# A change to a kernel

A Trainium2 kernel in raw Bass. Each change is traced through the code before it is run; then its result is given, and at the end why.

## The inputs

From the reference program:

~~~python
D_MODEL = 2048
BATCH = 1
SEQ = 512
DEPTH = 1
GRID_W = 64
CTX_LEN = 256
EPS = 1e-6
A_HEADS = 8
A_DK = 128
A_DV = 128
A_W = A_HEADS * A_DV
A_CONV = 5
A_CHUNK = 64
B_HEADS = 8
B_KV = 2
B_HD = 128
B_W = B_HEADS * B_HD
Q_BLOCK = 128
ROPE_THETA = 10000.0
CONV_CH = 2 * A_HEADS * A_DK + A_W
IN_COLS = 2 * A_HEADS * A_DK + 2 * A_W + 4 * A_HEADS + 2 * B_W + 2 * B_KV * B_HD + 2 * D_MODEL
kernel_name = 'hybrid_gdn_gqa_dit_block'
_drawn_inputs = setup_inputs
def setup_inputs(seed: int = 0) -> dict:
    key = jax.random.key(seed)
    ks = jax.random.split(key, 18)
    f32 = jnp.float32
    nrm = lambda k, shape, s: jax.random.normal(k, shape, f32) * s
    dt = jnp.exp(jax.random.uniform(ks[9], (DEPTH, 2, A_HEADS), f32,
                                    minval=float(np.log(1e-3)), maxval=float(np.log(1e-1))))
    return {
        'x': nrm(ks[0], (BATCH, SEQ, D_MODEL), 1.0),
        'c': nrm(ks[1], (BATCH, D_MODEL), 1.0),
        'ctx': nrm(ks[2], (BATCH, CTX_LEN, D_MODEL), 1.0),
        'c_ctx': nrm(ks[3], (D_MODEL,), 1.0),
        'w_mod': nrm(ks[4], (DEPTH, D_MODEL, 3 * D_MODEL), 0.5 * D_MODEL ** -0.5),
        'b_mod': nrm(ks[5], (DEPTH, 3 * D_MODEL), 0.01),
        'norm_w': 1.0 + nrm(ks[6], (DEPTH, D_MODEL), 0.02),
        'w_in': nrm(ks[7], (DEPTH, D_MODEL, IN_COLS), D_MODEL ** -0.5),
        'conv_w': nrm(ks[8], (DEPTH, A_CONV, CONV_CH), A_CONV ** -0.5),
        'a_log': jnp.log(jax.random.uniform(ks[10], (DEPTH, 2, A_HEADS), f32, minval=1.0, maxval=16.0)),
        'dt_bias': dt + jnp.log(-jnp.expm1(-dt)),
        'a_norm_w': 1.0 + nrm(ks[11], (DEPTH, A_DV), 0.02),
        'q_norm_w': 1.0 + nrm(ks[12], (DEPTH, B_HD), 0.02),
        'k_norm_w': 1.0 + nrm(ks[13], (DEPTH, B_HD), 0.02),
        'w_proj_a': nrm(ks[14], (DEPTH, A_W, D_MODEL), A_W ** -0.5),
        'w_proj_b': nrm(ks[15], (DEPTH, B_W, D_MODEL), B_W ** -0.5),
        'w_out': nrm(ks[16], (DEPTH, D_MODEL, D_MODEL), D_MODEL ** -0.5),
    }
def setup_inputs(seed=0):
    import zlib
    import numpy as np
    out = dict(_drawn_inputs(seed))
    spreads = {}
    factors = {'ctx': 5.595,
     'c_ctx': 4.62,
     'b_mod': 8.0,
     'norm_w': 8.0,
     'a_log': 2.847,
     'a_norm_w': 8.0,
     'q_norm_w': 8.0,
     'k_norm_w': 8.0}
    for name, (base, spread) in spreads.items():
        noise = np.random.default_rng([zlib.crc32(name.encode()), seed]).standard_normal(out[name].shape)
        drawn = base * np.exp(spread * noise) if base else spread * noise
        out[name] = __import__('jax').numpy.asarray(drawn.astype(out[name].dtype))
    for name, factor in factors.items():
        out[name] = (out[name] * factor).astype(out[name].dtype)
    return out
~~~

## The kernel

This version passes the check below. Parts that the changes do not touch are left out, as marked.

~~~python
from contextlib import ExitStack
import numpy as np
import concourse.bass as bass
from concourse import mybir
P = 128
DM = 2048
SEQ = 512
CTX = 256
TOK = SEQ + CTX
HEADS = 8
CONV = 5
KV = 2
HD = 128
KT = DM // P
LT = SEQ // P
CT = CTX // P
NT = LT + CT
# ... lines 18 to 25 left out
NCONST = SEL + 8
def shape_constants():
# ... lines 28 to 37 left out
    tok = np.arange(SEQ)
# ... lines 39 to 80 left out
        at = [n for n, p in enumerate(pieces) if p["g"] == gi]
# ... lines 82 to 85 left out
def scan_plan():
    at, end = {}, 0
# ... lines 88 to 102 left out
    for step in range(NT):
        for half in range(2):
            lat, last = step >= CT, step == NT - 1
# ... lines 106 to 121 left out
def build(nc, x, c, ctx, c_ctx, w_mod, b_mod, norm_w, w_in, conv_w, a_log, dt_bias, a_norm_w, q_norm_w,
# ... lines 123 to 125 left out
    GROUPS, PIECES = projection_plan()
# ... lines 127 to 134 left out
    PAS = [gi for gi, g in enumerate(GROUPS) if g["kind"] == "pa"]
    G_BKV = G_AB + 1
    GATES = [gi for gi, g in enumerate(GROUPS) if g["kind"] == "gate"]
    BQS = [gi for gi, g in enumerate(GROUPS) if g["kind"] == "bq"]
    OUTS = [gi for gi, g in enumerate(GROUPS) if g["kind"] == "out"]
    N_GATE0 = GROUPS[GATES[0]]["first"]
    N_BQ0 = GROUPS[BQS[0]]["first"]
    N_PA0 = GROUPS[PAS[0]]["first"]
# ... lines 143 to 177 left out
    A_CONST, A_SMALL, A_RING = 0, 6688, 11104
    A_MASKS = 4 * NCONST
    A_X64 = A_MASKS + 1024
    assert A_X64 + 1024 <= A_SMALL
    A_H = A_RING + 24576
    A_C = A_H + 65536
    A_G = A_C + 32768
    A_T = A_G + 65536
    def at(name, shape, off, dt=f32):
        return nc.alloc_sbuf_tensor_at(name, shape, dt, offset=base + off)
    consts = at("consts", [P, NCONST], A_CONST)
    tri_r = [at(f"triangle{d}", [P, P], A_MASKS + 512 * d, f32r) for d in (0, 1)]
# ... lines 190 to 221 left out
    h_hi = at("h_hi", [P, KT, SEQ], A_H, f32r)
    h_lo = at("h_lo", [P, KT, SEQ], A_H + 32768, f32r)
    A_MODS = [A_H + 24576, A_H + 28672, A_H + 57344, A_H + 61440, A_C + 12288, A_C + 28672]
    raw_mod = [at(f"w_raw_mod{i}", [P, 1024], a) for i, a in enumerate(A_MODS)]
    RING_MOD = len(raw_mod)
    hc_hi = at("hc_hi", [P, KT, CTX], A_C, f32r)
    hc_lo = at("hc_lo", [P, KT, CTX], A_C + 16384, f32r)
    xnT = at("xnT", [P, KT, TOK], A_G)
    A_X = [A_G + 49152, A_G + 57344, A_H + 8192, A_H + 16384, A_H + 40960, A_H + 49152]
    xt = [at(f"x_rows{t}", [P, DM], a) for t, a in enumerate(A_X)]
    junk = at("junk", [P, DM], A_T)
    rows = at("rows", [97, P], A_T + 8192)
    crows = at("conv_rows", [120, P], A_T + 8704)
    modv = at("mod_vec", [P, 2, KT, 2], A_T + 9216)
    mrow = at("mod_rows", [P, 512], A_T + 9728)
    G_Q, G_K, G_V, G_O = A_G, A_G + 16384, A_G + 32768, A_G + 49152
    qT = at("qT", [P, HEADS, SEQ], G_Q)
    kTl = at("kT_latent", [P, HEADS, SEQ], G_K)
    vl = at("v_latent", [P, LT, 1024], G_V)
    kTc = at("kT_context", [P, HEADS, CTX], G_O)
    vc = at("v_context", [P, CT, 1024], G_O + 8192)
    RAWW = 776
    rawc = [at(f"conv_in{i}", [P, RAWW], A_T + 4 * RAWW * i) for i in range(2)]
    ab_c = at("ab_columns", [P, TOK], A_T)
    acc = [at(f"conv_acc{i}", [P, 772], A_T + 8 * RAWW + 3104 * i) for i in range(2)]
    ab_t = [at(f"logit_tmp{i}", [P, NT * 16], A_T + 8 * RAWW + 384 * i) for i in range(5)]
    kvst = [at(f"kv_stage{i}", [P, 512], A_T + 2048 * i) for i in range(NT)]
    LL = at("L", [P, 2, 4, P], A_C)
    AT = at("scoresT", [P, 2, 4, P], A_C + 4096)
    KR = at("k_rows", [P, 2, 4, P], A_C + 8192)
    GMH = [at(f"decay_rhs_hi{d}", [P, 4, P], A_C + 12288 + 2048 * d, f32r) for d in (0, 1)]
    GML = [at(f"decay_rhs_lo{d}", [P, 4, P], A_C + 16384 + 2048 * d, f32r) for d in (0, 1)]
    DD = [at(f"decay{d}", [P, 4, P], A_C + 20480 + 2048 * d) for d in (0, 1)]
    DIAG = at("L_diagonal", [P, 2, 4, 32], A_C + 24576)
    UPPER = at("L_upper", [P, 4, 32], A_C + 25600)
    YY, RR, ZZ = ([at(f"{n}{d}", [P, 4, P], A_C + 12288 + 4096 * o + 2048 * d) for d in (0, 1)]
                  for o, n in enumerate(("invT", "resid", "zval")))
    XC = [at(f"inv32{d}", [P, 4, 32], A_C + 24576 + 512 * d) for d in (0, 1)]
    YC = [at(f"inv32T{d}", [P, 4, 32], A_C + 25600 + 512 * d) for d in (0, 1)]
    PM = at("couple", [P, 4, 64], A_C + 26624)
    BL = at("inv_blocks", [P, 32, 32], A_C + 27648)
    OUTER = at("inv_outer", [P, 256], A_C + 31744)
    g_hi = at("g_hi", [P, NT * 16], A_T + 12288, f32r)
    g_lo = at("g_lo", [P, NT * 16], A_T + 12672, f32r)
    X64 = at("inv64", [P, 4, 64], A_X64)
    SS = at("states", [P, 2, HEADS, P], A_T)
    gst = [at(f"gate_stage{i}", [P, 512], A_T + 8192 + 2048 * i) for i in range(2)]
    o_acc = at("o_acc", [P, LT, 1024], G_O)
    bqr = at("bq_rows", [P, LT, 1024], A_C)
    kvr = at("kv_rows", [P, NT, 512], A_C + 16384)
    raw_modg = [at(f"w_raw_modg{i}", [P, 1024], A_C + 4096 * (i + 1)) for i in range(2)]
    gsum = [at(f"gate_sum{i}", [P, 512], (A_C + 12288, A_C + 14336, G_V + 10240, G_V + 12288)[i]) for i in range(4)]
    gsum_all = at("gate_sums", [P, DM], A_H + 22528)
    pa_gate = [at(f"pa_gates{i}", [P, 512], A_H + 53248 + 2048 * i) for i in range(2)]
    pa_out = [at(f"pa_stage{i}", [P, 512], A_H + 57344 + 2048 * i) for i in range(2)]
    sqj = at("square_out", [P, P], A_T + 12288)
# ... lines 278 to 287 stand in the diff
    probs = [at(f"probs{i}", [P, TOK], A_H + 47104 + 3072 * i) for i in range(2)]
    cs = at("cos_sin", [P, LT, 128], G_V)
    qtab = at("q_tab", [P, LT, 256], G_V + 2048)
    ktab = at("k_tab", [P, LT, 256], G_V + 6144)
    btmp = at("b_tmp", [P, 512], A_H + 63488)
    rt = [at(f"rope{i}", [P, 8, 64], A_T + 2048 * i) for i in range(4)]
    zst = [at(f"z_stage{i}", [P, 512], A_C + 28672 + 2048 * i) for i in range(2)]
    a_hi = at("a_hi", [P, 8, SEQ], A_G, f32r)
    a_lo = at("a_lo", [P, 8, SEQ], A_G + 16384, f32r)
    b_hi = at("b_hi", [P, 8, SEQ], A_G + 32768, f32r)
    b_lo = at("b_lo", [P, 8, SEQ], A_G + 49152, f32r)
    m_hi = at("m_hi", [P, KT, SEQ], A_H, f32r)
    m_lo = at("m_lo", [P, KT, SEQ], A_H + 32768, f32r)
    gsig = [at(f"gates{i}", [P, 2, 512], A_C + 4096 * i) for i in range(4)]
    mtmp = [at(f"m_tmp{i}", [P, 512], A_T + 2048 * i) for i in range(4)]
    grow = at("gate_rows", [P, DM], A_C + 16384)
    xr = at("x_again", [P, LT, DM], A_G)
    ost = [at(f"out_stage{i}", [P, 512], A_G + 40960 + 2048 * i) for i in range(4)]
    gate_scr = nc.dram_tensor("gate_scratch", [48, P, SEQ], f32, kind="Internal").ap()
# ... lines 307 to 313 left out
    with ExitStack() as stack:
        PS = stack.enter_context(nc.psum_tensor("psum", [P, 8 * 512], f32))
        sems = {}
        def S(name):
            if name not in sems:
                sems[name] = stack.enter_context(nc.semaphore(name))
            return sems[name]
        def bank(b, n=512, off=0):
            return PS[:, b * 512 + off:b * 512 + off + n]
        def bank4(b, w=128):
            return PS[:, b * 512:b * 512 + 4 * w].rearrange("p (u n) -> p u n", u=4)
        def other32(b):
            return PS[:, b * 512 + 128:b * 512 + 256].rearrange("p (u n) -> p u n", u=4)
        ident = consts[:, IDENT:IDENT + P]
# ... lines 328 to 352 left out
        def accs_free_needed(eng, gi):
            g = GROUPS[gi]
            if g["kind"] == "mod" and gi >= 2:
                eng.wait_ge(S("mod_evac"), gi - 1)
            if g["kind"] == "conv" and gi - G_CONV0 >= 2:
                eng.wait_ge(S("conv_raw"), 2 * (gi - G_CONV0 - 1))
            if g["kind"] == "ab":
                eng.wait_ge(S("v_evac"), 8)
            if g["kind"] == "bkv":
                eng.wait_ge(S("conv_raw"), 24)
            if g["kind"] == "gate":
                k = GATES.index(gi)
                if k < 2:
                    eng.wait_ge(S("kv_evac"), 2 * k + 2)
                else:
                    eng.wait_ge(S("gate_evac"), 2 * (k - 1))
                if k >= GATES_FIRST:
                    eng.wait_ge(S("bq_evac"), LT)
            if g["kind"] == "bq":
                k = BQS.index(gi)
                if k == 0:
                    eng.wait_ge(S("gate_evac"), 2 * GATES_FIRST - 2)
                else:
                    eng.wait_ge(S("a_tmp"), HEADS)
# ... lines 377 to 383 stand in the diff
                if g["j"] < 2:
                    eng.wait_ge(S("exp_done"), 31 + g["j"])
                elif g["j"] < 4:
                    eng.wait_ge(S("grow_evac"), 2 * (g["j"] - 1))
                else:
                    eng.wait_ge(S("m_psum"), 2 * (g["j"] - 3))
            if g["kind"] == "out":
                k = g["j"]
                if k < 2:
                    eng.wait_ge(S("m_psum"), 12 + 4 * k)
                else:
                    eng.wait_ge(S("out_psum"), 4 * (k - 1))
        block = stack.enter_context(nc.Block())
        @block.sync
        def _(sp):
            def load_unit(p):
                pr = PAIRS[p]
                for d in (0, 1):
# ... lines 402 to 405 left out
                    dst = (XC, YC)[d][d]
                    sp.dma_start(dst[:], block_out[pr["items"][d], 4 * d:4 * d + 4].rearrange("u p j -> p u j")).then_inc(
# ... lines 408 to 494 left out
        def _(pool):
# ... lines 496 to 575 left out
            for t in range(NT):
                pool.dma_start(kvr[:, t, :], kv_scr[t]).then_inc(S("kv_in"), 16)
            for i in range(2):
                pool.wait_ge(S(f"gate_spill{i}"), 16 * HEADS)
            def z_load(k):
                if k >= 2:
                    if k - 2 < HEADS:
                        pool.wait_ge(S("a_tmp"), k - 1)
                    else:
                        pool.wait_ge(S("b_tmp"), k - 1 - HEADS)
# ... lines 586 to 620 left out
            for i in range(2):
                pool.wait_ge(S(f"gate_spill{i}"), 16 * len(GATES))
            pool.wait_ge(S("w_used"), N_PA0)
# ... lines 624 to 635 left out
            pool.wait_ge(S("qt_ready"), HEADS)
# ... lines 637 to 650 left out
        def _(act):
# ... lines 652 to 656 left out
            def hi_part(n):
# ... lines 658 to 664 left out
                act.activation(part(whi[i % 2], p), part(place, p), ACT.Copy).then_inc(S("w_hi"), 1)
# ... lines 666 to 673 left out
            def x_columns(t):
                for q4 in range(4):
                    n = 4 * t + q4
                    act.wait_ge(S("xt_ready"), n + 1)
                    act.activation(xnT[:, 4 * q4:4 * q4 + 4, t * P:(t + 1) * P], bank4(n % 4), ACT.Copy).then_inc(
                        S("xt_evac"), 1)
            def h_hi_parts(j):
                for k in range(4 * j, 4 * j + 4):
                    act.wait_ge(S("h_ready"), k + 1)
                    act.activation(h_hi[:, k, :], xnT[:, k, 0:SEQ], ACT.Copy)
                    act.activation(hc_hi[:, k, :], xnT[:, k, SEQ:TOK], ACT.Copy).then_inc(S("h_hi"), 1)
            def conv_raw(ci):
# ... lines 686 to 693 left out
                lat = act.activation(rawc[ci % 2][:, 2:2 + SEQ], bank(b0 + it["j"]), ACT.Copy)
                if it["what"] == "q":
                    lat.then_inc(S("conv_raw"), 1)
                else:
                    act.activation(rawc[ci % 2][:, 518:774], bank(b0 + 2, 256, 256 * it["j"]), ACT.Copy).then_inc(
                        S("conv_raw"), 1)
            def conv_silu(ci):
# ... lines 701 to 707 left out
                dst = qT if it["what"] == "q" else kTl
                ln(act.activation(dst[:, h, :], a[:, 0:SEQ], ACT.Silu))
# ... lines 710 to 712 left out
                act.activation(a[:, 0:SEQ], dst[:, h, :], ACT.Square).then_inc(S("item_ready"), 1)
            def prepare(slot):
                k, u = slot["kind"], UNITS[slot["item"]]
                i = u["i"]
                if k == "kt":
# ... lines 718 to 720 left out
                    for d in (0, 1):
                        for w in range(4):
                            h = 4 * u["half"] + w
                            ins = act.activation(KR[:, d, w, :], bank4(7)[:, w, :], ACT.Copy,
                                                 scale=DEC[:, u["tile"] * 2 + d, 1, h:h + 1])
                    ins.then_inc(S("k_rows"), 1)
                elif k == "decay":
                    for d in (0, 1):
# ... lines 729 to 733 left out
                        act.activation(DD[d][:], bank4(4 + 2 * d), ACT.Exp).then_inc(S("decay"), 1)
                elif k == "at":
                    for d in (0, 1):
# ... lines 737 to 739 left out
                        act.activation(AT[:, d], bank4(4 + 2 * d), ACT.Copy).then_inc(S("scoresT"), 1)
            def diagonal_blocks(p):
                for d in (0, 1):
# ... lines 743 to 747 left out
                    for q in range(4):
                        act.activation(YY[d][32 * q:32 * q + 32, :, 32 * q:32 * q + 32], YC[d][32 * q:32 * q + 32],
                                       ACT.Copy)
                    for q in (2 * d, 2 * d + 1):
                        c = 32 * (q % 2)
                        ins = act.activation(X64[32 * q:32 * q + 32, :, c:c + 32], XC[d][32 * q:32 * q + 32], ACT.Copy)
                    ins.then_inc(S("diag"), 1)
            def scan(slot):
# ... lines 756 to 758 left out
                for d in (0, 1):
                    ps = bank4(4 + 2 * d + slot["i"] % 2)
                    done = S(f"gd{d}")
                    if k == "correct6":
                        act.wait_ge(S(f"gy{d}"), slot["pair"] + 1)
                        for u in range(4):
                            col = unit_col(d, pr["tiles"][d], 4 * pr["half"] + u)
                            ins = act.activation(YY[d][:, u, :], YY[d][:, u, :], ACT.Copy, scale=betar[:, col:col + 1])
                        ins.then_inc(done, 1)
                    elif k == "z":
                        act.wait_ge(S(f"gp{d}"), slot["i"] + 1)
                        act.activation(ZZ[d][:], ps, ACT.Copy).then_inc(done, 1)
            def bq_rows(j):
# ... lines 772 to 774 left out
                for t in range(LT):
                    act.activation(bqr[:, t, 512 * j:512 * j + 512], bank(4 * j + t), ACT.Copy).then_inc(S("bq_evac"), 1)
            spills = [0]
            def gate_rows(n, j):
# ... lines 779 to 788 left out
                if k >= 2:
                    act.wait_ge(S(f"gate_spill{k % 2}"), 16 * (k // 2))
                act.activation(gst[k % 2][:], bank(2 * (GATES.index(pg) % 2) + j),
                               ACT.Silu if row < 16 else ACT.Sigmoid).then_inc(S("gate_evac"), 1)
                act.wait_ge(S("gate_evac"), k + 1)
                act.dma_start(gate_scr[row], gst[k % 2][:]).then_inc(S(f"gate_spill{k % 2}"), 16)
# ... lines 795 to 799 left out
            def q_squares(j, *tiles):
                act.wait_ge(S("bq_evac"), 4 * (j + 1))
                for t in tiles:
                    for h in range(4):
                        square(16 * j + 4 * t + h, bqr[:, t, (4 * j + h) * P:(4 * j + h + 1) * P])
# ... lines 805 to 814 left out
            for n in range(N_PA0):
                if n == N_GATE0:
                    act.wait_ge(S("conv_done"), 24)
                    act.wait_ge(S("prep"), 4)
                    for t in range(NT):
# ... lines 820 to 823 left out
                        act.activation(kvst[t][:], bank(t), ACT.Copy).then_inc(S("kv_evac"), 1)
# ... lines 825 to 834 left out
                for gi, g in enumerate(MODS):
                    if n == g["last"] + 1:
# ... lines 837 to 839 left out
                        act.activation(mrow[:], bank(6 + gi % 2), ACT.Copy).then_inc(S("mod_rows"), 1)
# ... lines 841 to 857 left out
                if r == 11:
                    act.wait_ge(S("kv_in"), 16 * NT)
                    for t in range(NT):
                        for kv in range(KV):
                            square(32 + 2 * t + kv, kvr[:, t, kv * P:(kv + 1) * P])
                    qk_std(1, 32, 44)
                if 7 <= r < 11:
                    for h in (2 * (r - 7), 2 * (r - 7) + 1):
                        act.wait_ge(S("a_tmp"), h + 1)
                        act.activation(a_hi[:, h, :], atmp[h % 2][:], ACT.Copy).then_inc(S("a_hi"), 1)
# ... lines 868 to 880 left out
                if n == GROUPS[G_BKV]["first"] + 4:
                    act.wait_ge(S("w_used"), GROUPS[G_AB]["last"] + 1)
                    act.wait_ge(S("conv_done"), 24)
                    act.activation(ab_c[:, 0:SEQ], bank(6), ACT.Copy)
                    act.activation(ab_c[:, SEQ:TOK], bank(7, 256, 256), ACT.Copy).then_inc(S("ab_cols"), 1)
# ... lines 886 to 898 left out
                if n == GROUPS[G_BKV]["first"] + 6:
                    act.wait_ge(S("cum"), 1)
                    act.activation(DEC[:].rearrange("p a b c -> p (a b c)"), bank(6, NT * 2 * 24), ACT.Exp).then_inc(
                        S("prep_act"), 1)
                if n == N_GATE0:
                    for t in range(NT):
                        act.wait_ge(S("kv_evac"), t + 1)
                        act.dma_start(kv_scr[t], kvst[t][:]).then_inc(S("kv_spill"), 16)
                for q in range(4):
                    for s in slots_at(n, q):
                        if "item" in s:
                            prepare(s)
                        else:
                            scan(s)
                    if q in (0, 2):
                        gate_rows(n, q // 2)
# ... lines 915 to 933 stand in the diff
                    act.wait_ge(S("pt_ready"), i - 1)
                act.activation(probs[i % 2][:], PS[:, (i % 2) * 1024:(i % 2) * 1024 + TOK], ACT.Exp,
                               bias=nmax[:, i:i + 1], scale=HD ** -0.5, accum_out=rsum[:, i:i + 1]).then_inc(
                    S("exp_done"), 1)
            att_exp(0)
            for i in range(32):
# ... lines 940 to 946 stand in the diff
                if qt == 0 and h >= 1:
                    act.wait_ge(S("pv_done"), h)
                act.wait_ge(S("pt_ready"), i + 1)
                act.activation(pt_hi[:, :, qt * P:(qt + 1) * P],
                               PS[:, 2048:2048 + TOK].rearrange("p (t n) -> p t n", t=NT), ACT.Copy).then_inc(
                    S("pt_evac"), 1)
                if i == 1:
                    act.activation(v_hl[:, :, 0:256], kvr[:, :, 256:512], ACT.Copy).then_inc(S("kt_evac"), 1)
                if qt == 1 and h >= 1:
                    act.wait_ge(S("b_tmp"), h)
                    act.activation(b_hi[:, h - 1, :], btmp[:], ACT.Copy).then_inc(S("b_hi"), 1)
            hi_part(N_MERGE0 + 1)
            act.wait_ge(S("b_tmp"), HEADS)
            act.activation(b_hi[:, HEADS - 1, :], btmp[:], ACT.Copy).then_inc(S("b_hi"), 1)
            for n in range(N_MERGE0, NP):
                if n > N_MERGE0:
                    hi_part(n + 1)
                j = n - N_MERGE0 - 2
                if j >= 0 and j % 2 == 0 and j // 2 < 8:
                    for m in (j, j + 1):
                        act.wait_ge(S("m_tmp"), m + 1)
                        act.activation(m_hi[:, m, :], mtmp[2 * (m % 2)][:], ACT.Copy).then_inc(S("m_hi"), 1)
        @block.vector
        def _(dve):
# ... lines 971 to 975 left out
            def lo_part(n):
# ... lines 977 to 980 left out
                dve.tensor_tensor(part(wlo[i % 2], p), part(raw_of(n)[0], p), part(whi[i % 2], p).bitcast(f32),
                                  ALU.subtract).then_inc(S("w_lo"), 1)
# ... lines 983 to 998 left out
            def mod_columns(gi):
# ... lines 1000 to 1005 left out
                dst = modv[:, g["scale"], k0:k0 + 4, :]
                if not g["scale"]:
                    dve.tensor_tensor(dst, src, b, ALU.add).then_inc(S("mod_evac"), 1)
                    return
                dve.tensor_tensor(dst, src, b, ALU.add).then_inc(S("mod_evac"), 1)
                dve.wait_ge(S("mod_evac"), gi + 1)
                ln(dve.scalar_tensor_tensor(out=dst, in0=dst, scalar=1.0,
                                            in1=cols[:, 32 + k0:36 + k0].unsqueeze(2).to_broadcast([P, 4, 2]),
                                            op0=ALU.add, op1=ALU.mult))
            def h_columns(j):
                dve.wait_ge(S("xt_evac"), 4 * NT)
                for k in range(4 * j, 4 * j + 4):
                    for v, (a0, a1) in enumerate(((0, SEQ), (SEQ, TOK))):
# ... lines 1019 to 1021 left out
            def h_lo_parts(j):
                for k in range(4 * j, 4 * j + 4):
                    dve.wait_ge(S("h_hi"), k + 1)
                    dve.tensor_tensor(h_lo[:, k, :], xnT[:, k, 0:SEQ], h_hi[:, k, :].bitcast(f32),
                                      ALU.subtract).then_inc(S("h_lo"), 1)
                    dve.tensor_tensor(hc_lo[:, k, :], xnT[:, k, SEQ:TOK], hc_hi[:, k, :].bitcast(f32),
                                      ALU.subtract).then_inc(S("h_lo"), 1)
# ... lines 1029 to 1046 left out
            def v_rows(ci):
                h = ITEMS[ci]["head"]
                dve.wait_ge(S("item_pe"), ci + 1)
                dve.tensor_copy(vl[:, :, h * P:(h + 1) * P], bank4(6))
                dve.tensor_copy(vc[:, :, h * P:(h + 1) * P], bank(7, 256, 128).rearrange("p (t n) -> p t n", t=CT)).then_inc(
                    S("v_evac"), 1)
            def negated_blocks(i, d):
# ... lines 1054 to 1056 left out
                for q in range(4):
                    own = slice(32 * q, 32 * q + 32)
                    neg = consts[own, NEG32 + 32 * d:NEG32 + 32 * d + 32].unsqueeze(1).to_broadcast([32, 4, 32])
                    dst = UPPER[own] if d else DIAG[own, 0]
                    ins = dve.tensor_tensor(dst, LL[own, d, :, own], neg, ALU.mult)
# ... lines 1062 to 1065 left out
            def prepare(slot):
                k, u = slot["kind"], UNITS[slot["item"]]
                i, tile, half = u["i"], u["tile"], u["half"]
                if k == "gram":
                    dve.wait_ge(S("gram_mm"), i + 1)
                    for d in (0, 1):
# ... lines 1072 to 1075 left out
                        for w in range(4):
                            col = unit_col(d, tile, 4 * half + w)
                            ins = dve.scalar_tensor_tensor(out=LL[:, d, w, :], in0=bank4(5)[:, w, :],
# ... lines 1079 to 1083 left out
                elif k == "qk":
                    dve.wait_ge(S("qk_mm"), u["li"] + 1)
                    for d in (0, 1):
                        dve.wait_ge(S("L"), 2 * i + d + 1)
                        dve.tensor_tensor(DD[d][:], bank4(7), DD[d][:], ALU.mult).then_inc(S("decayed"), 1)
            def inverse_blocks(p):
                for d in (0, 1):
                    dve.wait_ge(S("inv_in"), 32 * (p + 1))
                    src, dst = ((XC, YC), (YC, XC))[d]
                    dve.transpose(dst[d][:].rearrange("p u n -> p (u n)"), src[d][:].rearrange("p u n -> p (u n)")).then_inc(
                        S("inv32"), 1)
            def scan(slot):
# ... lines 1096 to 1100 left out
                for d in (0, 1):
                    tile = pr["tiles"][d]
                    b = 4 + 2 * d + slot["i"] % 2
                    ps = bank4(b)
# ... lines 1105 to 1108 left out
                    if k == "couple6":
                        r0 = 64 * d
                        dve.tensor_copy(PM[r0:r0 + 64], bank4(b, 64)[r0:r0 + 64]).then_inc(done, 1)
                    elif k == "couple5":
                        for c0, _ in HALF_BLOCKS[d]:
                            ins = dve.tensor_copy(PM[c0:c0 + 32, :, 0:32], bank4(b, 32)[c0:c0 + 32])
                        ins.then_inc(done, 1)
                    elif k == "correct6":
                        r0, c0 = 64 * d, 64 * (1 - d)
                        dve.tensor_scalar(YY[d][r0:r0 + 64, :, c0:c0 + 64], bank4(b, 64)[r0:r0 + 64], -1.0, None,
                                          ALU.mult).then_inc(S(f"gy{d}"), 1)
                    elif k == "correct5":
                        if p == 0:
                            dve.wait_ge(S("zeroed"), 6)
                        for c0, r0 in HALF_BLOCKS[d]:
                            dve.tensor_scalar(YY[d][c0:c0 + 32, :, r0:r0 + 32], bank4(b, 32)[c0:c0 + 32], -1.0, None, ALU.mult)
# ... lines 1125 to 1134 left out
                    elif k == "qs":
                        first = p < 2 * CT + 4
# ... lines 1137 to 1186 left out
            def a_lo_part(h):
                dve.wait_ge(S("a_hi"), h + 1)
                dve.tensor_tensor(a_lo[:, h, :], atmp[h % 2][:], a_hi[:, h, :].bitcast(f32), ALU.subtract).then_inc(
# ... lines 1190 to 1203 left out
            def rope_sums(rows_t, tab_t, nh):
# ... lines 1205 to 1208 left out
                ln(dve.tensor_tensor(x1, rt[0][:, 0:nh, :], rt[1][:, 0:nh, :], ALU.subtract))
# ... lines 1210 to 1220 left out
            def q_tile(j, t, parts=(0, 1)):
                rv = bqr[:, t, 512 * j:512 * j + 512].rearrange("p (h n) -> p h n", h=4)
# ... lines 1223 to 1228 left out
                rope_sums(rv, qtab[:, t, :], 4).then_inc(S("q_rot"), 1)
                dve.wait_ge(S("q_rot"), 4 * j + t + 1)
            def k_tile(t):
                rv = kvr[:, t, 0:256].rearrange("p (h n) -> p h n", h=2)
# ... lines 1233 to 1236 left out
                else:
                    ins = dve.tensor_tensor(rv, rv, wrow[:, 128:256].unsqueeze(1).to_broadcast([P, 2, P]), ALU.mult)
                    ins.then_inc(S("k_ctx_rows"), 1)
# ... lines 1240 to 1251 left out
            for n in range(N_PA0):
# ... lines 1253 to 1344 left out
                if n == GROUPS[G_BKV]["first"] + 7:
# ... lines 1346 to 1349 left out
                    dve.tensor_tensor(g_lo[:], gdec[:], g_hi[:].bitcast(f32), ALU.subtract).then_inc(S("prep"), 1)
# ... lines 1351 to 1356 left out
            def att_max(i):
                dve.wait_ge(S("sc_ready"), i + 1)
                ln(dve.reduce_max(nmax[:, i:i + 1], PS[:, (i % 2) * 1024:(i % 2) * 1024 + TOK], axis=AX.X))
                dve.tensor_scalar(nmax[:, i:i + 1], nmax[:, i:i + 1], -float(HD ** -0.5), None, ALU.mult).then_inc(
                    S("negmax"), 1)
            def b_gated(h):
# ... lines 1363 to 1365 left out
                dve.tensor_tensor(btmp[:], bank(6), zst[k % 2][:], ALU.mult).then_inc(S("b_tmp"), 1)
            def b_lo_part(h):
                dve.wait_ge(S("b_hi"), h + 1)
                dve.tensor_tensor(b_lo[:, h, :], btmp[:], b_hi[:, h, :].bitcast(f32), ALU.subtract).then_inc(S("b_lo"), 1)
            def pa_gated(m):
                dve.wait_ge(S("w_used"), N_PA0 + m + 1)
                dve.wait_ge(S(f"pa_gate{m % 2}"), 16 * (m // 2 + 1))
                if m >= 2:
                    dve.wait_ge(S(f"pa_spill{m % 2}"), 16 * (m // 2))
                dve.tensor_tensor(pa_out[m % 2][:], bank(7), pa_gate[m % 2][:], ALU.mult).then_inc(S("pa_mul"), 1)
            def q_lo_part(h, b):
                dve.wait_ge(S("qt_evac"), h + 1)
                dve.tensor_tensor(q_lo[:, h, :], bank(b), q_hi[:, h, :].bitcast(f32), ALU.subtract).then_inc(S("att_lo"), 1)
            def pt_lo_part(i):
                h, qt = divmod(i, 4)
                own = slice(qt * P, qt * P + P)
                dve.wait_ge(S("pt_evac"), i + 1)
                src = PS[:, 2048:2048 + TOK].rearrange("p (t n) -> p t n", t=NT)
                if h >= 6:
                    dve.tensor_tensor(pt_lo_c[:, :, own], src, pt_hi[:, :, own].bitcast(f32), ALU.subtract).then_inc(S("pt_lo"), 1)
                    return
# ... lines 1387 to 1403 stand in the diff
                dve.tensor_scalar(probs[i % 2][:], probs[i % 2][:], rsum[:, i:i + 1], None, ALU.mult).then_inc(
                    S("p_norm"), 1)
                if i:
# ... lines 1407 to 1413 stand in the diff
                if i % 2:
                    pa_gated(i // 2)
                else:
                    lo_part(N_PA0 + i // 2 + 1)
                if i % 4 == 1 and i >= 5:
                    b_lo_part(i // 4 - 1)
                if i == 2:
                    dve.wait_ge(S("kt_evac"), 3)
                    dve.tensor_tensor(v_hl[:, :, 256:512], kvr[:, :, 256:512], v_hl[:, :, 0:256].bitcast(f32),
                                      ALU.subtract).then_inc(S("att_lo"), 1)
            pt_lo_part(31)
            lo_part(N_MERGE0 + 1)
            b_gated(HEADS - 1)
            b_lo_part(HEADS - 1)
            for n in range(N_MERGE0, NP):
                if n > N_MERGE0:
# ... lines 1430 to 1435 left out
                if e >= 2 and e % 2 == 0 and e // 2 <= 8:
# ... lines 1437 to 1447 left out
                    for m in (2 * j, 2 * j + 1):
                        dve.wait_ge(S("m_hi"), m + 1)
                        dve.tensor_tensor(m_lo[:, m, :], mtmp[2 * (m % 2)][:], m_hi[:, m, :].bitcast(f32),
                                          ALU.subtract).then_inc(S("m_lo"), 1)
# ... lines 1452 to 1455 left out
        def _(pe):
            pe.wait_ge(S("const_in"), 16)
            pe.wait_ge(S("rows_in"), 80)
            pe.transpose(bank(0, 97), rows[:], ident[0:97, 0:97]).then_inc(S("rowsT"), 1)
            def x_transposes(t):
                pe.wait_ge(S("xn"), t + 1)
                for q4 in range(4):
# ... lines 1463 to 1465 left out
                    for u in range(4):
                        k = 4 * q4 + u
                        ins = pe.transpose(bank4(n % 4)[:, u, :], xt[t][:, k * P:(k + 1) * P], ident)
# ... lines 1469 to 1474 left out
            def item_work(ci):
# ... lines 1476 to 1478 left out
                if it["what"] == "v":
                    if ci > 8:
                        pe.wait_ge(S("v_evac"), ci - 8)
                    for t in range(LT):
                        pe.transpose(bank4(6)[:, t, :], a[:, t * P:(t + 1) * P], ident)
                    for t in range(CT):
                        ins = pe.transpose(bank(7, P, 128 + t * P), a[:, 516 + t * P:516 + (t + 1) * P], ident)
# ... lines 1486 to 1499 left out
            def prepare(slot):
# ... lines 1501 to 1503 left out
                if k == "kt":
# ... lines 1505 to 1509 left out
                    for w, h in enumerate(heads):
                        ins = pe.transpose(bank4(7)[:, w, :], kT_of(h, tile), ident)
                    ins.then_inc(S("k_rows_mm"), 1)
                elif k == "decay":
                    for d in (0, 1):
# ... lines 1515 to 1519 left out
                        pe.matmul(bank4(4 + 2 * d), tri_r[d][:], GMH[d][:], start=True, stop=False)
                        pe.matmul(bank4(4 + 2 * d), tri_r[d][:], GML[d][:], start=False, stop=True).then_inc(S("decay_mm"), 1)
                elif k == "gram":
# ... lines 1523 to 1525 left out
                    for w, h in enumerate(heads):
                        kt = kT_of(h, tile)
                        ins = pe.matmul(bank4(5)[:, w, :], kt, kt, start=True, stop=True)
                    ins.then_inc(S("gram_mm"), 1)
                elif k == "qk":
                    pe.wait_ge(S("k_rows"), i + 1)
                    for w, h in enumerate(heads):
                        ins = pe.matmul(bank4(7)[:, w, :], qT[:, h, tile * P:(tile + 1) * P], kT_of(h, tile), start=True, stop=True)
                    ins.then_inc(S("qk_mm"), 1)
                elif k == "at":
                    for d in (0, 1):
                        pe.wait_ge(S("masked"), 2 * li + d + 1)
                        for w in range(4):
                            ins = pe.transpose(bank4(4 + 2 * d)[:, w, :], DD[d][:, w, :], ident)
                        ins.then_inc(S("scoresT_mm"), 1)
            def scan(slot):
# ... lines 1542 to 1547 left out
                def ready(d):
# ... lines 1549 to 1559 left out
                    if k == "az":
                        pe.wait_ge(S("scores_in"), 32 * (p - 2 * CT + 1))
                    if k == "kz":
                        pe.wait_ge(S("k_rows_in"), 32 * (p + 1))
                def blocks(d, u):
                    b = 4 + 2 * d + i % 2
                    if k == "couple6":
                        r0, c0 = 64 * (1 - d), 64 * d
                        return pe.matmul(bank4(b, 64)[c0:c0 + 64, u, :], LL[r0:r0 + 64, d, u, c0:c0 + 64],
                                         YY[d][r0:r0 + 64, u, r0:r0 + 64], start=True, stop=True)
                    if k == "correct6":
                        c0 = 64 * d
                        return pe.matmul(bank4(b, 64)[c0:c0 + 64, u, :], X64[c0:c0 + 64, u, :],
                                         PM[c0:c0 + 64, u, :], start=True, stop=True)
                    if k == "couple5":
                        for c0, r0 in HALF_BLOCKS[d]:
                            ins = pe.matmul(bank4(b, 32)[c0:c0 + 32, u, :], LL[r0:r0 + 32, d, u, c0:c0 + 32],
                                            YC[d][r0:r0 + 32, u, :], start=True, stop=True)
                        return ins
                    for c0, r0 in HALF_BLOCKS[d]:
                        pe.matmul(bank4(b, 32)[c0:c0 + 32, u, :], XC[d][c0:c0 + 32, u, :],
# ... lines 1581 to 1593 left out
                for d in (0, 1):
                    tile = pr["tiles"][d]
                    ps = bank4(4 + 2 * d + i % 2)
# ... lines 1597 to 1610 left out
            def piece(n, halves=(0, 1), ks=None):
# ... lines 1612 to 1630 left out
                if whole[n]:
                    place, loaded, count = raw_of(n)
                    pe.wait_ge(loaded, count)
                    if kind == "ab":
                        for dst, parts in ((bank(6), (h_hi, h_lo)), (bank(7, 256, 256), (hc_hi, hc_lo))):
                            for k0 in range(0, KT, 4):
                                for v, h_ in enumerate(parts):
                                    for q in range(4):
                                        ins = pe.matmul(dst[32 * q:32 * q + 32], part3(place, p)[:, k0 + q, :],
# ... lines 1640 to 1667 left out
                if gi == BQS[0] and first:
                    for pair in ((0, 1), (2, 3)):
                        if pair[0]:
                            pe.wait_ge(S("gate_evac"), 2 * GATES_FIRST)
# ... lines 1672 to 1687 left out
                for kk in ks or range(p["nk"]):
# ... lines 1689 to 1694 left out
                    if kind in ("conv", "gate", "merge"):
                        src = (h_hi, h_lo)
                        b0 = 3 * ((gi - G_CONV0) % 2)
                        if kind == "gate":
                            b0 = 2 * (GATES.index(gi) % 2)
# ... lines 1700 to 1716 left out
                                pe.wait_ge(S("prep"), 4)
                                pe.wait_ge(S("triangles"), 2)
                                pe.wait_ge(S("kv_evac"), NT)
                            for s in slots_at(n, kk):
                                if "item" in s:
                                    prepare(s)
                                else:
                                    scan(s)
                    elif kind in ("bkv", "bq", "out"):
                        b0 = {"out": 4 * (g.get("j", 0) % 2), "bq": 4 * g.get("half", 0)}.get(kind, 0)
                        for t in range(NT if kind == "bkv" else LT):
                            if kind == "out":
                                l = (m_hi[:, k, t * P:(t + 1) * P], m_lo[:, k, t * P:(t + 1) * P])
                            elif t < LT:
                                l = (h_hi[:, k, t * P:(t + 1) * P], h_lo[:, k, t * P:(t + 1) * P])
                            else:
                                l = (hc_hi[:, k, (t - LT) * P:(t - LT + 1) * P], hc_lo[:, k, (t - LT) * P:(t - LT + 1) * P])
# ... lines 1734 to 1751 stand in the diff
                    piece(early, ks=(kk,))
                for t in range(NT):
                    if n == X_AT[t] + 4:
                        x_transposes(t)
                if n == X_AT[1]:
                    pe.wait_ge(S("conv_rows_in"), 16)
                    pe.transpose(bank(5, 120), crows[:], ident[0:120, 0:120]).then_inc(S("rowsT"), 1)
                for gi in range(len(MODS)):
                    if n == COLS_AT[gi]:
                        mod_cols(mrow, 6 + gi % 2, "mod", gi + 1)
                r = n - N_FIN
                if 6 <= r < 10:
                    if r == 6:
                        pe.wait_ge(S("y_ready"), LT)
                    for h in (2 * (r - 6), 2 * (r - 6) + 1):
                        if h >= 4:
                            pe.wait_ge(S("a_tmp"), h - 3)
                        for t in range(LT):
                            ins = pe.transpose(bank4(4 + h % 4)[:, t, :], o_acc[:, t, h * P:(h + 1) * P], ident)
                        ins.then_inc(S("yt_ready"), 1)
                for gi, g in enumerate(CONVS):
                    e = n - g["last"] - g["late"]
                    if e in (3, 4):
                        item_work(2 * gi + e - 3)
                if n == GROUPS[G_BKV]["first"] + 4:
                    pe.wait_ge(S("ab_cols"), 1)
                    for t in range(NT):
                        ins = pe.matmul(bank(6, 32, 32 * t), ab_c[:, t * P:(t + 1) * P], consts[:, EYE32:EYE32 + 32],
                                        start=True, stop=True)
                    ins.then_inc(S("ab_rows"), 1)
                if n == GROUPS[G_BKV]["first"] + 6:
                    pe.wait_ge(S("prep"), 2)
                    sums = bank(6, NT * 2 * 24).rearrange("p (t d w h) -> p t d w h", d=2, w=3, h=8)
                    logs = gdec[:].rearrange("p (t d h) -> p t d h", d=2, h=8)
                    for d in (0, 1):
# ... lines 1787 to 1809 stand in the diff
                three(bank(b), q, (k_hi[:, kv, 0:512], k_lo[kv][:, 0:512]), True, True)
                three(bank(b + 1, 256), q, (k_hi[:, kv, 512:TOK], k_lo[kv][:, 512:TOK]), True, True).then_inc(S("sc_ready"), 1)
            def values(h):
# ... lines 1813 to 1837 stand in the diff
                if i:
                    pe.wait_ge(S("pt_lo"), i)
                for t in range(NT):
                    ins = pe.transpose(PS[:, 2048 + t * P:2048 + (t + 1) * P], probs[i % 2][:, t * P:(t + 1) * P], ident)
                ins.then_inc(S("pt_ready"), 1)
            piece(N_MERGE0)
            values(HEADS - 1)
            for n in range(N_MERGE0, NP):
                if n > N_MERGE0:
                    piece(n)
                if n == N_MERGE0 + 1:
                    pe.wait_ge(S("pt_lo"), 32)
                    pe.wait_ge(S("b_tmp"), HEADS)
                    pe.wait_ge(S("pa_mul"), 16)
                    pe.wait_ge(S("gsum_in"), 16)
                    for q in range(4):
# ... lines 1854 to 1857 left out
def kernel(**inputs):
# ... lines 1859 to 1864 left out
    out = nc.dram_tensor("out_dram", (1, SEQ, DM), mybir.dt.float32, kind="ExternalOutput").ap()
    build(nc, *args, out)
    return run_bass_kernel_spmd(nc, [arrays], core_ids=[0]).results[0]["out_dram"]
~~~

## The check

Each version is built for the chip and then run in the instruction-level simulator with its race detector on. The run must end, and the outputs must be finite and agree with the reference within bounds. A version can fail by a data race, a semaphore race, a deadlock, NaN or inf, wrong values, a read of memory that it has not written, or a refusal by the build. The simulator fills memory that was never written with NaN and refuses most reads of bytes that still belong to an earlier tile. The race detector takes semaphore waits and drains, with what follows from them, as order. Queue order serves between TensorE's matmuls and transposes, except in the row-tile case below; on another engine it does not order a compute instruction's write after an earlier compute instruction's read, whatever the distance. It also counts as data races, when nothing orders them, two engines on one PSUM bank and 32-partition quadrant, reads included; two matmuls from different row tiles of one tiling mode into one bank and quadrant; and two Pool instructions in which different Q7 cores both read or both write the same 16 partitions, the cores being counted from each operand's start partition. A wait on an engine's compute instruction covers its earlier compute instructions. Most reads of SBUF or PSUM bytes last written under another tensor's name are refused, padding included.

## Change 1, to the kernel above

~~~diff
--- before.py
+++ after.py
@@ -278,10 +278,10 @@
     q_hi = at("att_q_hi", [P, HEADS, SEQ], A_H, f32r)
     q_lo = at("att_q_lo", [P, HEADS, SEQ], G_V + 16384, f32r)
     k_hi = at("att_k_hi", [P, KV, TOK], A_H + 16384, f32r)
-    k_lo = [at(f"att_k_lo{kv}", [P, TOK], (A_H + 30720, A_T + 8192)[kv], f32r) for kv in range(KV)]
+    k_lo = [at(f"att_k_lo{kv}", [P, TOK], (A_H + 30720, A_MASKS)[kv], f32r) for kv in range(KV)]
     v_hl = at("att_v", [P, NT, 512], A_C + 16384, f32r)
     pt_hi = at("probsT_hi", [P, NT, SEQ], A_H + 34816, f32r)
-    pt_lo_a = at("probsT_lo_a", [P, 4, 1024], A_C, f32r)
+    pt_lo_a = at("probsT_lo_a", [P, 4, SEQ], A_T, f32r)
     pt_lo_b = at("probsT_lo_b", [P, 2, SEQ], G_V + 12288, f32r)
     pt_lo_c = at("probsT_lo_c", [P, NT, SEQ], A_H, f32r)
     atmp = [at(f"a_tmp{i}", [P, 512], A_C + 2048 * i) for i in range(2)]
@@ -377,7 +377,7 @@
             if g["kind"] == "pa":
                 if g["m"] == 0:
                     eng.wait_ge(S("a_lo"), HEADS)
-                    eng.wait_ge(S("att_lo"), 6)
+                    eng.wait_ge(S("att_lo"), 3)
                 else:
                     eng.wait_ge(S("pa_mul"), g["m"])
             if g["kind"] == "merge":
@@ -915,19 +915,15 @@
             def q_columns(h, b):
                 act.wait_ge(S("qt_ready"), h + 1)
                 act.activation(q_hi[:, h, :], bank(b), ACT.Copy).then_inc(S("qt_evac"), 1)
-            def k_columns(kv):
-                act.wait_ge(S("kt_ready"), kv + 1)
-                act.activation(k_hi[:, kv, :], PS[:, (4 + 2 * kv) * 512:(4 + 2 * kv) * 512 + TOK], ACT.Copy).then_inc(
-                    S("kt_evac"), 1)
             act.wait_ge(S("w_used"), N_PA0)
-            k_columns(0)
-            q_columns(0, 0)
-            q_columns(1, 1)
+            act.wait_ge(S("kt_ready"), 1)
+            act.activation(k_hi[:, 0, :], PS[:, 2048:2048 + TOK], ACT.Copy).then_inc(S("kt_evac"), 1)
+            q_columns(0, 6)
+            act.wait_ge(S("kt_ready"), 2)
+            act.activation(k_hi[:, 1, 0:512], bank(7), ACT.Copy)
+            act.activation(k_hi[:, 1, 512:TOK], bank(5, 256, 256), ACT.Copy).then_inc(S("kt_evac"), 1)
             gate_rows(N_PA0, 0)
             gate_rows(N_PA0, 1)
-            q_columns(2, 2)
-            q_columns(3, 3)
-            k_columns(1)
             def att_exp(i):
                 act.wait_ge(S("negmax"), i + 1)
                 if i >= 2:
@@ -940,7 +936,7 @@
                 h, qt = divmod(i, 4)
                 if i % 2 == 0:
                     hi_part(N_PA0 + i // 2 + 1)
-                if qt == 2 and 3 <= h < 7:
+                if qt == 2 and h < 7:
                     q_columns(h + 1, 6)
                 if i < 31:
                     att_exp(i + 1)
@@ -1387,17 +1383,15 @@
                 dve.tensor_tensor(pt_lo_a[:, :, own], src[:, 0:4], pt_hi[:, 0:4, own].bitcast(f32), ALU.subtract)
                 dve.tensor_tensor(pt_lo_b[:, :, own], src[:, 4:6], pt_hi[:, 4:6, own].bitcast(f32), ALU.subtract).then_inc(
                     S("pt_lo"), 1)
-            def k_lo_part(kv):
-                dve.wait_ge(S("kt_evac"), kv + 1)
-                dve.tensor_tensor(k_lo[kv][:], PS[:, (4 + 2 * kv) * 512:(4 + 2 * kv) * 512 + TOK],
-                                  k_hi[:, kv, :].bitcast(f32), ALU.subtract).then_inc(S("att_lo"), 1)
-            k_lo_part(0)
-            for h in range(4):
-                q_lo_part(h, h)
+            dve.wait_ge(S("kt_evac"), 1)
+            dve.tensor_tensor(k_lo[0][:], PS[:, 2048:2048 + TOK], k_hi[:, 0, :].bitcast(f32), ALU.subtract).then_inc(
+                S("att_lo"), 1)
+            q_lo_part(0, 6)
+            dve.wait_ge(S("kt_evac"), 2)
+            dve.tensor_tensor(k_lo[1][:, 0:512], bank(7), k_hi[:, 1, 0:512].bitcast(f32), ALU.subtract)
+            dve.tensor_tensor(k_lo[1][:, 512:TOK], bank(5, 256, 256), k_hi[:, 1, 512:TOK].bitcast(f32),
+                              ALU.subtract).then_inc(S("att_lo"), 1)
             att_max(0)
-            for i in range(2):
-                dve.wait_ge(S(f"gate_spill{i}"), 16 * len(GATES))
-            k_lo_part(1)
             for i in range(32):
                 dve.wait_ge(S("exp_done"), i + 1)
                 ln(dve.reciprocal(rsum[:, i:i + 1], rsum[:, i:i + 1]))
@@ -1407,7 +1401,7 @@
                     pt_lo_part(i - 1)
                 if i < 31:
                     att_max(i + 1)
-                if i % 4 == 2 and 3 <= i // 4 < 7:
+                if i % 4 == 2 and i // 4 < 7:
                     q_lo_part(i // 4 + 1, 6)
                 if i % 4 == 1 and i >= 5:
                     b_gated(i // 4 - 1)
@@ -1734,18 +1728,26 @@
                             ins = three(bank(b0 + t), l, (wh[:, kk, :], wl[:, kk, :]), st, sp_)
                 if kind != "gate" and kk == p["nk"] - 1:
                     ins.then_inc(S("w_used"), 1)
-            def k_transposes():
-                pe.wait_ge(S("k_ctx_rows"), CT)
-                pe.wait_ge(S("bq_evac"), 2 * LT)
-                for kv in range(KV):
-                    for t in range(NT):
-                        ins = pe.transpose(PS[:, (4 + 2 * kv) * 512 + t * P:(4 + 2 * kv) * 512 + (t + 1) * P],
-                                           kvr[:, t, kv * P:(kv + 1) * P], ident)
-                    ins.then_inc(S("kt_ready"), 1)
+            def q_transposes(h, b):
+                pe.wait_ge(S("q_rot"), LT if h < 4 else 2 * LT)
+                for t in range(LT):
+                    ins = pe.transpose(bank4(b)[:, t, :], bqr[:, t, h * P:(h + 1) * P], ident)
+                ins.then_inc(S("qt_ready"), 1)
+            def k_transposes(kv):
+                for t in range(NT):
+                    dst = PS[:, 2048 + t * P:2048 + (t + 1) * P]
+                    if kv:
+                        dst = bank(7, P, t * P) if t < LT else bank(5, P, 256 + (t - LT) * P)
+                    ins = pe.transpose(dst, kvr[:, t, kv * P:(kv + 1) * P], ident)
+                ins.then_inc(S("kt_ready"), 1)
             pe.wait_ge(S("silu_c"), 1)
             for n in range(N_PA0):
-                if n == N_PA0 - 2:
-                    k_transposes()
+                if n == N_PA0 - 1:
+                    pe.wait_ge(S("k_ctx_rows"), CT)
+                    pe.wait_ge(S("bq_evac"), 2 * LT)
+                    k_transposes(0)
+                    q_transposes(0, 6)
+                    k_transposes(1)
                 piece(n, ks=(3,) if n in EARLY_AT else (1, 2, 3) if n == BRIDGE else None)
                 if n in BEFORE_LAST:
                     early, kk = BEFORE_LAST[n]
@@ -1787,23 +1789,15 @@
                         for w, m in enumerate(((LE, GT, ONES), (GE, LT_, ONES))[d]):
                             ins = pe.matmul(sums[:, :, d, w, :], consts[:, m:m + P], logs[:, :, d, :], start=True, stop=True)
                     ins.then_inc(S("cum"), 1)
-            def q_transposes(h, b):
-                pe.wait_ge(S("q_rot"), LT if h < 4 else 2 * LT)
-                for t in range(LT):
-                    ins = pe.transpose(bank4(b)[:, t, :], bqr[:, t, h * P:(h + 1) * P], ident)
-                ins.then_inc(S("qt_ready"), 1)
-            for h in range(4):
-                if h % 2 == 0:
-                    pe.wait_ge(S("gate_evac"), 2 * len(GATES) - 2 + h)
-                q_transposes(h, h)
             def scores(i):
                 h, qt = divmod(i, 4)
                 if i < 2:
-                    pe.wait_ge(S("att_lo"), 3 + 2 * i)
+                    pe.wait_ge(S("att_lo"), 2)
+                    pe.wait_ge(S("gate_evac"), 2 * len(GATES) - 2 + 2 * i)
                 else:
                     pe.wait_ge(S("exp_done"), i - 1)
-                if h >= 4 and qt == 0:
-                    pe.wait_ge(S("att_lo"), h + 4)
+                if h >= 1 and qt == 0:
+                    pe.wait_ge(S("att_lo"), 4 if h == 1 else h + 4)
                 b = 2 * (i % 2)
                 q = tuple(part[:, h, qt * P:(qt + 1) * P] for part in (q_hi, q_lo))
                 kv = h // (HEADS // KV)
@@ -1813,25 +1807,30 @@
                 pe.wait_ge(S("pt_lo"), 4 * h + 4)
                 if h >= 1:
                     pe.wait_ge(S("b_tmp"), h)
-                if h == 0:
-                    pe.wait_ge(S("att_lo"), 7)
-                if 3 <= h < 7:
+                if h < 7:
                     pe.wait_ge(S("att_lo"), h + 5)
                 kv = h // (HEADS // KV)
                 for t in range(NT):
-                    lo = pt_lo_c[:, t, :] if h >= 6 else pt_lo_a[:, t, 0:SEQ] if t < 4 else pt_lo_b[:, t - 4, :]
+                    lo = pt_lo_c[:, t, :] if h >= 6 else pt_lo_a[:, t, :] if t < 4 else pt_lo_b[:, t - 4, :]
                     v = tuple(v_hl[:, t, half + kv * P:half + (kv + 1) * P] for half in (0, 256))
                     ins = three(bank(6), v, (pt_hi[:, t, :], lo), t == 0, t == NT - 1)
                 ins.then_inc(S("pv_done"), 1)
             scores(0)
             for i in range(32):
+                h, qt = divmod(i, 4)
+                half_first = i == 0 or qt == 3
+                if half_first:
+                    piece(N_PA0 + i // 2, (i % 2,))
                 if i < 31:
                     scores(i + 1)
-                h, qt = divmod(i, 4)
-                if qt == 2 and 3 <= h < 7:
-                    pe.wait_ge(S("b_tmp"), h)
+                if qt == 2 and h < 7:
+                    if h:
+                        pe.wait_ge(S("b_tmp"), h)
+                    else:
+                        pe.wait_ge(S("att_lo"), 3)
                     q_transposes(h + 1, 6)
-                piece(N_PA0 + i // 2, (i % 2,))
+                if not half_first:
+                    piece(N_PA0 + i // 2, (i % 2,))
                 if qt == 0 and h >= 1:
                     values(h - 1)
                 pe.wait_ge(S("p_norm"), i + 1)
~~~

### Trace

1. The diff, hunk by hunk.
- Allocation: `k_lo[1]` moves from `A_T + 8192` to `A_MASKS`; `pt_lo_a` moves from `A_C` to `A_T`, shape `[P, 4, SEQ]`.
- `accs_free_needed`: the first `pa` group waits `att_lo >= 3` instead of 6.
- ACT before the loop: evacuates k0 from banks 4-5, q0 from bank 6, k1 from bank 7 and bank 5 columns 256-511; q1..q3 leave.
- ACT loop: `q_columns(h + 1, 6)` for every `h < 7`.
- DVE before the loop: `k_lo[0]`, `q_lo_part(0, 6)`, `k_lo[1]`; the `gate_spill` waits are removed.
- DVE loop: `q_lo_part` for every `h < 7`.
- PE: k0, q0 and k1 transposes at `n == N_PA0 - 1`.
- PE `scores`, `values` and loop: new `att_lo` and `gate_evac` counts; the `pa` half goes first when `i == 0 or qt == 3`.

2. Does `k_lo[1]` fit at `A_MASKS`? It takes 768 × 4 = 3072 bytes. `NCONST` is `SEL + 8`, and `SEL` is left out. The assert guarantees only `A_MASKS + 2048 <= 6688`. The room to `A_SMALL` is 3072 or more only if `NCONST <= 904`. The printed names suggest `IDENT`, `LE`, `GT`, `GE`, `LT_`, `ONES` at 128 columns each (768), `NEG32` 64, `EYE32` 32, `SEL` 8, which sum to 872, giving `A_MASKS` = 3488 and an end at 6560. That fits, but other columns may be in the lines left out. `tri_r` and `X64` are used by `decay` and `correct6` in the scan slots, which PE issues inside gate pieces. The write waits `kt_evac >= 2`, which follows the k1 transposes at `N_PA0 - 1`. The finishing work at `r = n - N_FIN` (`y_ready`, `yt_ready`) follows the scan in the same loop, so the PE reads precede `kt_ready`. ACT's writes of `X64` precede its `kt_evac` increment, which covers them.

3. `pt_lo_a` at `A_T`: 4 × 512 × 4 = 8192 bytes, covering `rt[0..3]` and `SS`, ending where `gst[0]` starts. `rt` is used by `rope_sums` on DVE, closed by `dve.wait_ge(S("q_rot"), 4 * j + t + 1)`; the k rope lines are left out. The first write, `pt_lo_part(0)`, waits `pt_evac >= 1`, downstream of the whole prelude. All four columns `own` are written before `values(h)` waits `pt_lo >= 4h + 4`. The move frees `bqr` at `A_C`, which later q transposes read.

4. The removed `gate_spill` waits protected `gst` at `A_T + 8192`, the old place of `k_lo[1]`. Nothing new is written there, so they go without loss.

5. `att_lo` increments, all on DVE, in order: 1 `k_lo[0]`; 2 `q_lo[0]`; 3 `k_lo[1]`; at i = 2, 4 `q_lo[1]` then 5 `v_hl` low; i = 6 gives 6 (`q_lo[2]`); i = 14 gives 8 (`q_lo[4]`); i = 26 gives 11 (`q_lo[7]`). So `q_lo[h]` is h + 4 for h >= 2 and 4 for h = 1, matching `4 if h == 1 else h + 4`. `values(0)` waits 5, covering the v low part and bank 6's read; `values(6)` waits 11. `scores(16)` reads `k_lo[1]` after waiting 8. The counts agree.

6. Cycles in the loop. PE at i = 2: `scores(3)` waits `exp_done >= 2`, then `q_transposes(1, 6)`. ACT at i = 2 runs `q_columns(1, 6)` before `att_exp(3)`; exp 0..2 are already issued, so PE proceeds. At i = 3 PE's `scores(4)` waits `att_lo >= 4`, produced at DVE i = 2 after `att_max(3)` and `qt_evac >= 2`, both available. At i = 6, `b_tmp >= 1` comes from DVE i = 5 after `values(0)` at PE i = 4. `piece(N_PA0 + 1, (1,))` moved ahead of `scores(4)` keeps piece order. No cycle appears. `q_rot >= 2 * LT` was met the same way before.

7. Bank 5 is now shared. k0 fills `PS[:, 2048:2816]`: bank 4 and bank 5 columns 0-255. `k_transposes(1)` writes t = 4, 5 to `bank(5, P, 256 + (t - LT) * P)`, columns 256-511 of bank 5, all 128 partitions. Can a reader of k0 be in bank 5 while those transposes write? The Trainium skill, PSUM — Partial Sum Buffer, states that a different address in the same bank and quadrant still collides, and the check counts such pairs as data races.
- PE order at `n == N_PA0 - 1`: k0 (`kt_ready` 1), q0 (`qt_ready` 1), k1 (`kt_ready` 2), then `piece(N_PA0 - 1)`.
- ACT's first line is `act.wait_ge(S("w_used"), N_PA0)`. That count needs piece `N_PA0 - 1` done, and it is issued after k1. Matmuls complete in program order on TensorE, and a wait on a compute instruction covers its engine's earlier compute instructions. So ACT's k0 read follows the k1 writes; the gate increment of `w_used` is left out, but this closes the PE-ACT pair as printed.

8. The other pair on bank 5: ACT against DVE.
- DVE: `dve.wait_ge(S("kt_evac"), 1)`, then the `k_lo[0]` subtract reads `PS[:, 2048:2048 + TOK]`, banks 4 and 5, and increments `att_lo` to 1.
- ACT after `kt_evac` 1: `q_columns(0, 6)` waits `qt_ready >= 1` (already met); `kt_ready >= 2` (already met); copy of `bank(7)`; then `act.activation(k_hi[:, 1, 512:TOK], bank(5, 256, 256), ACT.Copy)`, which reads bank 5.
- What orders that ACT read after the DVE read? ACT waits on no `att_lo` value here; both its waits are PE semaphores, incremented before PE waits on anything from DVE's attention prelude. In the other direction DVE's read waits only `kt_evac >= 1`, not 2, so it is not after ACT's read either.
- Both are released by the same event, ACT's k0 copy. Both touch bank 5 in all four quadrants. The Trainium skill, PSUM — Partial Sum Buffer, includes ScalarE read against VectorE read at disjoint columns among the colliding pairs. Before the change k1 sat in banks 6-7 and k0 in banks 4-5, so no bank was shared. This pair is unordered on every schedule: a bank conflict.

9. Remaining places. Bank 6: ACT reads q0, DVE reads after `qt_evac >= 1`, PE overwrites at i = 2 after `att_lo >= 3`; ordered. Bank 7: ACT reads, DVE after `kt_evac >= 2`, the first `pa` piece after `att_lo >= 3`. Probability transposes into banks 4-5 at i = 0 follow that piece in PE order, hence after `att_lo >= 3`. `scores(0)` writes banks 0-1 after `gate_evac >= 2·len − 2` and `scores(1)` banks 2-3 after `2·len`; which banks the last gate group uses depends on `len(GATES)`, 24 groups for 48 rows giving banks 2-3, consistent. Earlier readers of bank 6 were already overwritten by k1 in the former layout one piece earlier. All new operands are fp32 PSUM reads on ACT and DVE, one PSUM input each, and PE transposes within one bank.

10. Weighing. Counts, cycles and the `pt_lo_a` move close. The extent of `k_lo[1]` at `A_MASKS` rests on a left-out constant and is only a possible fault, met later at `kt_evac >= 2`. The certain fault is step 8: DVE's `k_lo[0]` read and ACT's `bank(5, 256, 256)` read share bank 5 with no wait between them. The forecast is a data race by PSUM bank conflict at the start of attention.

Verdict before the run: it fails with a data race (chance of passing: 7 in 100).

### Result

The version failed with a data race.

~~~text
PsumBankConflict: PSUM bank conflict (core 0): DVE READ(psum) and the earlier Activation READ(psum) both use PSUM bank 5, partitions 0-31, and nothing orders them: the earlier instruction is Activation instruction #961 and engine DVE is only synchronized with Activation instructions through #958.
Prior Instruction I-4045 : ACT Activation out=[dt.float32r@att_k_hi_166_set+1280:[[1536, 128], [1, 256]]] in=[dt.float32@psum_set+2816:[[4096, 128], [1, 256]], 0, 1, 0] func=ActivationFunctionType.Copy  update:S[kt_evac]++1
Current Instruction I-6749 : DVE TensorTensor wait:S[kt_evac]>=1 out=[dt.float32r@att_k_lo0_167_set:[[768, 128], [1, 768]]] in=[dt.float32@psum_set+2048:[[4096, 128], [1, 768]], dt.float32@att_k_hi_166_set:[[1536, 128], [1, 768]]] op=AluOpType.subtract  update:S[att_lo]++1
~~~

## Trying a fix

Step 8 found this fault. Activation #961, I-4045, reads bank 5 from element offset 2816 for `k_hi[:, 1, 512:TOK]`; DVE I-6749 is the `k_lo[0]` subtract, synchronized only through #958. A repair must hold ACT's read until `att_lo` reaches 1.

~~~diff
--- before.py
+++ after.py
@@ -922,4 +922,5 @@
             act.wait_ge(S("kt_ready"), 2)
             act.activation(k_hi[:, 1, 0:512], bank(7), ACT.Copy)
+            act.wait_ge(S("att_lo"), 1)
             act.activation(k_hi[:, 1, 512:TOK], bank(5, 256, 256), ACT.Copy).then_inc(S("kt_evac"), 1)
             gate_rows(N_PA0, 0)
~~~

DVE's `k_lo[0]` subtract needs only `kt_evac` 1, which ACT gives before the new wait, so no cycle forms; the opposite pair, DVE's `k_lo[1]` read, already waits for `kt_evac` 2. Later `att_lo` increments follow the counted one on DVE. The remaining risk is a fault this one hid, likeliest in the space of `k_lo[1]` at `A_MASKS`, which rests on left-out lines, or in the moved `pt_lo_a`. A pass is the likelier outcome. Chance of passing: 84 in 100.

The patched version passed the check.

The run confirms that the wait for `att_lo >= 1` cures the fault: ACT's bank 5 read for k1 now follows DVE's `k_lo[0]` read; the patched version was not run on a chip. "must hold" is too strong: the opposite order, DVE's read after ACT's, would also serve. Given up is overlap: ACT's last k1 copy and the `gate_rows` behind it wait for DVE. The forecast's risk at `A_MASKS` rested on left-out lines.

## Why change 1 failed

The check counts two engines on one PSUM bank and quadrant with nothing ordering them, reads included. The Trainium skill, PSUM — Partial Sum Buffer, says that such accesses collide when they overlap in time. Before the change k1 used banks 6-7, so bank 5 held k0 alone. On a chip, overlap of the two reads raises `PSUM_COLLISION` and mostly returns wrong data, by that page; no chip run is shown here.

The trace in hindsight. Step 8 decided it and named the pair in the message. The `att_lo` counts of step 5 and the 3072 bytes of step 2 hold on a recount.

Step 2 guessed `NCONST` = 872 from names, with the lines left out, and put the scan's slots before piece `N_PA0 - 1` although `slots_at` and `N_FIN` are defined in lines left out; the waits it named, `kt_evac >= 2` and behind it `kt_ready >= 2`, are printed. Step 2 also counted `decay` among the scan slots; the printed code handles it in `prepare`. Steps 3, 7 and 9 rested on left-out lines: the k rope waits, the gate increment of `w_used`, and the plan behind `GATES`, whose 24 groups step 9 took from the 48 printed rows of `gate_scr`.

The patched version keeps `k_lo[1]` at `A_MASKS` and `pt_lo_a` at `A_T`, so the check accepts both placements. It also leaves the first ACT wait at `kt_ready >= 1`, so the order of ACT's k0 read after the k1 transposes still comes from `w_used`, as step 7 has it, and the check accepts that too.

To carry over. When a change packs a second tensor into the free columns of a PSUM bank, list every engine's access to that bank, reads included, and check that waits, directly or through what follows from them, order each two accesses of different engines that share a 32-partition quadrant of the bank; between two reads either order serves.
